# A change to a kernel

A Trainium2 kernel in Tile. Each change is traced through the code before it is run; then its result is given, and at the end why.

## The inputs

From the reference program:

~~~python
D_MODEL = 1024
BATCH = 1
SEQ = 2048
DEPTH = 1
D_MIX = D_MODEL
HEAD_DIM = 64
ATT_WIDTH = D_MIX // 2
N_Q_HEADS = ATT_WIDTH // HEAD_DIM
N_KV_HEADS = 2
Q_WIDTH = N_Q_HEADS * HEAD_DIM
KV_WIDTH = N_KV_HEADS * HEAD_DIM
HY_WIDTH = D_MIX - ATT_WIDTH
HY_ORDER = 2
IN_PROJ_WIDTH = Q_WIDTH + 2 * KV_WIDTH + (HY_ORDER + 1) * HY_WIDTH
D_FF = 4 * D_MODEL
GRID_W = 64
Q_BLOCK = 128
ROPE_THETA = 10000.0
SHORT_CONV = 3
FILTER_EMB = 33
FILTER_HIDDEN = 64
N_DIRS = 2
N_FILT = HY_ORDER * N_DIRS * HY_WIDTH
SHORT_DECAY_PCT = 0.3
LONG_DECAY_PCT = 1.5
DECAY_TARGET = 1e-2
EPS = 1e-6
kernel_name = 'hymba_attn_hyena_encoder'
~~~

The reference program's inputs, by name, type and shape:

~~~text
x: float32 [1, 2048, 1024]
norm1_g: float32 [1, 1024]
w_in: float32 [1, 1024, 2304]
q_norm_g: float32 [1, 64]
k_norm_g: float32 [1, 64]
hy_conv_w: float32 [1, 3, 1536]
hy_conv_b: float32 [1, 1536]
filt_w1: float32 [1, 33, 64]
filt_b1: float32 [1, 64]
filt_w2: float32 [1, 64, 64]
filt_b2: float32 [1, 64]
filt_w3: float32 [1, 64, 64]
filt_b3: float32 [1, 64]
filt_w4: float32 [1, 64, 2048]
filt_freq: float32 [1, 64]
filt_deltas: float32 [1, 2048]
hy_skip_d: float32 [1, 2, 512]
attn_out_g: float32 [1, 512]
hy_out_g: float32 [1, 512]
w_out: float32 [1, 1024, 1024]
norm2_g: float32 [1, 1024]
w_mlp_in: float32 [1, 1024, 4096]
w_mlp_out: float32 [1, 4096, 1024]
final_g: float32 [1024]
~~~

## The kernel

This version passes the check below. Parts that the changes do not touch are left out, as marked.

~~~python
import math
from contextlib import ExitStack
from itertools import chain, islice
import numpy as np
import concourse.bass as bass
import concourse.tile as tile
from concourse import mybir
from concourse.masks import make_identity
F32 = mybir.dt.float32
F32R = mybir.dt.float32r
I32 = mybir.dt.int32
AF = mybir.ActivationFunctionType
ALU = mybir.AluOpType
AX = mybir.AxisListType
PSUM = bass.MemoryType.PSUM
DRAM = bass.MemoryType.DRAM
P = 128
SEQ = 2048
DM = 1024
NT = SEQ // P
ND = DM // P
HD = 64
NQ = 8
NKV = 2
G = NQ // NKV
QW = NQ * HD
HYW = 512
DFF = 4096
NF = DFF // 256
EPS = 1e-6
RSQRT_BITS = float(0x5F3759DF)
def f32(ap):
    return ap.bitcast(F32)
class Ctx:
    pass
def setup(tc, ctx, a):
    nc = tc.nc
    k = Ctx()
    k.nc, k.tc, k.a = nc, tc, a
    k.cpool = ctx.enter_context(tc.tile_pool(name="cpool", bufs=1))
    k.dram = ctx.enter_context(tc.tile_pool(name="dram", bufs=1, space=DRAM))
    k.ident = k.cpool.tile([P, P], F32, name="ident")
    make_identity(nc, k.ident)
    k.identr = k.cpool.tile([P, P], F32R, name="identr")
    nc.vector.tensor_copy(out=k.identr[:], in_=k.ident[:])
    k.norm = k.cpool.tile([P, 4], F32, name="norm")
    aligned(k.cpool, 64)
    k.q_d = k.dram.tile([NQ, P, SEQ], F32, name="q_d")
    k.k_d = k.dram.tile([NKV, 2, P, SEQ], F32, name="k_d")
    k.v_d = k.dram.tile([NT, P, NKV, HD], F32, name="v_d")
    k.aT_d = k.dram.tile([2, DM, SEQ], F32, name="aT_d")
    k.att_d = k.dram.tile([SEQ, QW], F32, name="att_d")
# ... lines 53 to 59 stand in the diff
    k.H_d = k.dram.tile([7, NF, 2, P, 512], F32, name="H_d")
    k.u_d = k.dram.tile([3 * HYW, SEQ], F32, name="u_d")
    return k
def aligned(pool, n):
    pool.tile([P, n // 4], F32, name="gap", bufs=1)
def sbuf(k, name, bufs=1, **kw):
    return k.tc.tile_pool(name=name, bufs=bufs, reuse_waits="tile", **kw)
class Banks:
    def __init__(self, k, name, single, double=()):
        self.bufs = {**dict(single), **dict(double)}
        self.double = dict(double)
        assert sum(self.bufs.values()) + sum(self.double.values()) <= 8
        self.cm = k.tc.tile_pool(name=name, bufs=1, space=PSUM, reuse_waits="tile")
    def __enter__(self):
        self.pool = self.cm.__enter__()
        return self
    def __exit__(self, *e):
        return self.cm.__exit__(*e)
    def get(self, tag, name, dtype=F32):
        shape = [P, 2, 512] if tag in self.double else [P, 512]
        return self.pool.tile(shape, dtype, name=name, tag=tag, bufs=self.bufs[tag])
def rstd_steps(k, pool, ssq, n, width, name, got):
    nc = k.nc
    y = pool.tile([P, width], F32, name=name + "y")
    r = pool.tile([P, width], F32, name=name, bufs=2)
    e = pool.tile([P, width], F32, name=name + "e")
    nc.vector.tensor_scalar(out=y[:], in0=ssq, scalar1=1.0 / n, scalar2=EPS, op0=ALU.mult, op1=ALU.add)
    yield
    nc.scalar.activation(out=e[:], in_=y[:], func=AF.Sqrt)
    yield
    nc.vector.reciprocal(out=r[:], in_=e[:])
    nc.vector.tensor_mul(out=e[:], in0=r[:], in1=r[:])
    nc.vector.scalar_tensor_tensor(out=e[:], in0=e[:], scalar=-0.5, in1=y[:], op0=ALU.mult, op1=ALU.mult)
    nc.vector.scalar_tensor_tensor(out=r[:], in0=e[:], scalar=1.5, in1=r[:], op0=ALU.add, op1=ALU.mult)
    got.append(r)
def rstd_from_root(*args):
    got = []
    pump(rstd_steps(*args, got), 3)
    return got[0]
def spaced(gen, n):
    for i, _ in enumerate(gen):
# ... lines 101 to 111 left out
def in_order(tc):
    e = mybir.EngineType
    return tc.manual_schedule(engines={e.PE, e.DVE, e.Activation, e.Pool})
def pump(gen, n=1):
    for _ in range(n):
        if gen is None or next(gen, "done") == "done":
            return
def mm3(k, out, l_hi, l_lo, r_hi, r_lo, start, stop):
    mm = k.nc.tensor.matmul
    mm(out, l_hi, r_hi, start=start, stop=False)
    mm(out, l_hi, r_lo, start=False, stop=False)
    mm(out, l_lo, r_hi, start=False, stop=stop)
XL, FL = 1, 3
def qkv_proj(k, pa, ps, side):
# ... lines 126 to 131 left out
    nc.scalar.dma_start(out=k.g1[:], in_=a["norm1_g"][0].rearrange("(d p) -> p d", p=P),
                        allow_slow_non_contiguous=True)
# ... lines 134 to 139 left out
    def load_w(c0, c1):
        for d in range(ND):
            raw = pa.tile([P, c1 - c0], F32, name=f"wraw{c0}", bufs=2)
# ... lines 143 to 150 left out
    def normed(t, xt):
        xs = pa.tile([P, DM], F32, name="xs", bufs=XL + 1)
        ssq = pa.tile([P, 1], F32, name="ssq")
        nc.scalar.activation(out=xs[:], in_=xt[:], func=AF.Square, accum_out=ssq[:])
        r = rstd_from_root(k, pa, ssq[:], DM, 1, "rstd")
        nc.scalar.mul(out=xs[:], in_=xt[:], mul=r[:])
        return xs
    def turned(t, xs):
        hi = pa.tile([P, ND, P], F32R, name="ah", bufs=2)
        lo = pa.tile([P, ND, P], F32R, name="al", bufs=2)
        for d0 in range(0, ND, 4):
            tp = ps.get("tp", "tp")
            for d in range(4):
                nc.tensor.transpose(tp[:, d * P:(d + 1) * P], xs[:, (d0 + d) * P:(d0 + d + 1) * P], k.ident[:])
            c = tp[:].rearrange("p (d t) -> p d t", t=P)
            nc.scalar.copy(out=hi[:, d0:d0 + 4], in_=c)
            nc.vector.tensor_sub(out=lo[:, d0:d0 + 4], in0=c, in1=f32(hi[:, d0:d0 + 4]))
        for i, part in enumerate((hi, lo)):
            nc.sync.dma_start(out=k.aT_d[i, :, t * P:(t + 1) * P].rearrange("(d p) t -> p d t", p=P), in_=f32(part[:]))
        return hi, lo
    def project(hi, lo, c0, cw):
        o = ps.get("qk", "qkv")
        for d in range(ND):
            mm3(k, o[:, :cw], hi[:, d], lo[:, d], wh[:, d, c0:c0 + cw], wl[:, d, c0:c0 + cw], d == 0, d == ND - 1)
        return o
    NH = NQ + NKV
    def taken(t, oq, okv):
        y = pa.tile([P, NH, HD], F32, name="y", bufs=2)
        nc.scalar.copy(out=y[:, :NQ], in_=oq[:].rearrange("p (h e) -> p h e", e=HD))
        nc.scalar.copy(out=y[:, NQ:], in_=okv[:, :P].rearrange("p (h e) -> p h e", e=HD))
        v = pa.tile([P, NKV, HD], F32, name="v")
        nc.scalar.copy(out=v[:], in_=okv[:, P:2 * P].rearrange("p (h e) -> p h e", e=HD))
        nc.sync.dma_start(out=k.v_d[t], in_=v[:])
        z = pa.tile([P, NH, HD], F32, name="z", bufs=2)
        nc.scalar.activation(out=z[:, :NQ], in_=oq[:].rearrange("p (h e) -> p h e", e=HD), func=AF.Square)
        nc.scalar.activation(out=z[:, NQ:], in_=okv[:, :P].rearrange("p (h e) -> p h e", e=HD), func=AF.Square)
        cs = pa.tile([P, 2, HD], F32, name="cs", bufs=2)
        nc.sync.dma_start(out=cs[:], in_=a["rope"][t * P:(t + 1) * P])
        for i, s in enumerate((slice(0, NQ), slice(NQ, NH))):
            n = s.stop - s.start
            nc.gpsimd.tensor_mul(out=y[:, s], in0=y[:, s], in1=qkg[:, i:i + 1].to_broadcast([P, n, HD]))
        w = pa.tile([P, NH, HD], F32, name="w", bufs=2)
        nc.gpsimd.tensor_mul(out=w[:], in0=y[:], in1=cs[:, 0:1].to_broadcast([P, NH, HD]))
        return y, z, w, cs
    def norm_rope(t, y, z, w, cs):
        ss = pa.tile([P, NH], F32, name="ss")
# ... lines 197 to 207 left out
        hl = pa.tile([P, NH, 2, HD], F32R, name="hl", bufs=FL)
        nc.scalar.copy(out=hl[:, :, 0], in_=w[:])
# ... lines 210 to 217 left out
    def finish(t, hl, kk, g):
        tp = ps.get("tq", "tq", F32R)
        for h in range(4):
            src = hl[:, 4 * g + h] if g < 2 else kk[:, h // 2, h % 2]
            nc.tensor.transpose(tp[:, h * P:(h + 1) * P], src.rearrange("p a e -> p (a e)"), k.identr[:])
        qs = pa.tile([P, 4, P], F32R, name="qs", bufs=3)
        nc.scalar.copy(out=qs[:], in_=f32(tp[:]).rearrange("p (h t) -> p h t", t=P))
        ts = slice(t * P, (t + 1) * P)
        if g < 2:
            dst = k.q_d[4 * g:4 * g + 4, :, ts].rearrange("h p t -> p h t")
# ... lines 228 to 230 left out
    xt, xs, aT, yz, hl = {}, {}, {}, {}, {}
# ... lines 232 to 269 left out
def u_proj(k, pu, ps):
# ... lines 271 to 273 left out
    H, NB = 512, 4
# ... lines 275 to 292 left out
        raw = pu.tile([P, ND, P], F32, name="uraw", bufs=2)
# ... lines 294 to 309 left out
    for _ in rest:
# ... lines 311 to 355 left out
def load_q(k, n):
# ... lines 357 to 359 left out
    src = k.q_d[kv * G:(kv + 1) * G, :, t * P:(t + 1) * P].rearrange("h p t -> p h t")
# ... lines 361 to 368 left out
def attention(k, a1, ps, side):
# ... lines 370 to 394 left out
        nc.scalar.copy(out=u.q2[HD:], in_=s[HD:].rearrange("p (h t) -> p h t", t=P))
    def weights(u, j):
# ... lines 397 to 430 left out
        nc.vector.reciprocal(out=r, in_=fv[:, :, HD])
# ... lines 432 to 450 left out
    total = NKV * NT * 16
    done = None
    due = 0.0
    pump(side, START)
    for step in range(-AHEAD, total + FIN + 1):
# ... lines 456 to 469 left out
        if len(hold) >= RUN + LAG or step >= total and hold:
            for x in hold[:RUN]:
                weighted(*x)
            if hold[RUN - 1][1] == 15:
                done, end = hold[0][0], step + FIN
            del hold[:RUN]
        if done and step >= end:
            finish(done)
            done = None
# ... lines 479 to 488 left out
FIN = 3
# ... lines 490 to 492 left out
NRAW = 4
def mix_weights(k, pool, part):
    nc, a = k.nc, k.a
    wo, raws = [], []
    for c in range(4):
        r0 = (4 * part + c) * P
        raw = pool.tile([P, DM], F32, name="oraw", tag="raw", bufs=NRAW)
        (nc.scalar if part else nc.sync).dma_start(out=raw[:], in_=a["w_out"][0, r0:r0 + P, :])
        raws.append(raw)
    yield
    for c, raw in enumerate(raws):
        g = k.go[:, 4 * part + c:4 * part + c + 1]
        hi, lo = (k.wa.tile([P, DM], F32R, name="wo", tag="op", bufs=NOP) for _ in range(2))
        nc.scalar.mul(out=hi[:], in_=raw[:], mul=g)
        nc.vector.scalar_tensor_tensor(out=lo[:], in0=raw[:], scalar=g, in1=f32(hi[:]),
                                       op0=ALU.mult, op1=ALU.subtract)
        wo.append((hi, lo))
        yield wo
def mix_setup(k, pool):
    nc, a = k.nc, k.a
    k.go = k.wa.tile([P, 8], F32, name="go")
    nc.scalar.dma_start(out=k.go[:, 0:4], in_=a["attn_out_g"][0].rearrange("(c p) -> p c", p=P),
                        allow_slow_non_contiguous=True)
# ... lines 516 to 524 stand in the diff
    hi = k.wa.tile([P, 4, P], F32R, name="oh", bufs=2)
    lo = k.wa.tile([P, 4, P], F32R, name="ol", bufs=2)
    k.nc.scalar.copy(out=hi[:], in_=src)
    k.nc.vector.tensor_sub(out=lo[:], in0=src, in1=f32(hi[:]))
    return hi, lo
def att_operands(k, ps, t, got):
    nc = k.nc
    ax = k.wa.tile([P, QW], F32, name="mx", bufs=2)
    nc.sync.dma_start(out=ax[:], in_=k.att_d[t * P:(t + 1) * P, :])
    yield
    yield
    sq = k.wa.tile([P, 4, P], F32, name="sq")
    ssq = k.wa.tile([P, 16], F32, name="assq", bufs=2)[:, :1]
    nc.scalar.activation(out=sq[:].rearrange("p c t -> p (c t)"), in_=ax[:], func=AF.Square, accum_out=ssq)
    tp = ps.get("s", "at")
    for c in range(4):
        nc.tensor.transpose(tp[:, c * P:(c + 1) * P], ax[:, c * P:(c + 1) * P], k.ident[:])
# ... lines 542 to 558 stand in the diff
    for c in range(4):
        mm3(k, d[:], hi[:, c], lo[:, c], wo[c][0][:, js], wo[c][1][:, js], c == 0, c == 3)
        yield
    k.nc.vector.scalar_tensor_tensor(out=h, in0=d[:], scalar=r[:], in1=h, op0=ALU.mult, op1=ALU.add)
def att_part(k, pool, ps, ts):
    nc, x = k.nc, k.a["x"][0]
    ops = []
    yield from att_operands(k, ps, ts[0], ops)
    for i, t in enumerate(ts):
        nxt = []
        steps = att_operands(k, ps, ts[i + 1], nxt) if i + 1 < len(ts) else iter(())
        for j in range(2):
            at = slice(t * P, (t + 1) * P), slice(j * 512, (j + 1) * 512)
            h = pool.tile([P, 512], F32, name="h", bufs=HB)
            nc.sync.dma_start(out=h[:], in_=x[at])
            for _ in project(k, ps, j, h[:], k.wo0, *ops):
                pump(steps)
                yield
            nc.sync.dma_start(out=k.h_d[at], in_=h[:])
        ops = nxt
CYCLE = (5, 1), (1, 0), (2, 0), (3, 1), (6, 0), (4, 1), (7, 0)
USES = 1, 2, 6, 7, 5, 3, 4
def products(n):
    return [(i - back, p) for i in range(n + 1) for p, back in CYCLE if 0 <= i - back < n]
def left_sums(engine, s1, s2, s3, s4, a11, a12, a21, a22):
    engine.tensor_add(out=s1, in0=a21, in1=a22)
    engine.tensor_sub(out=s2, in0=s1, in1=a11)
    engine.tensor_sub(out=s3, in0=a11, in1=a21)
    engine.tensor_sub(out=s4, in0=a12, in1=s2)
def right_sums(engine, t1, t2, t3, b11, b12, b22):
    engine.tensor_sub(out=t1, in0=b12, in1=b11)
# ... lines 590 to 663 stand in the diff
    nc, a = k.nc, k.a
    NB = 2 * DFF // 256
    raws, sums, ops, blk = {}, {}, {}, {}
    k.mi = None
    def load(n):
        raws[n] = []
        for i in range(2):
            raw = mo.tile([P, ND, P], F32, name="w1raw", tag="raw", bufs=NRAW)
            f0 = n % (NB // 2) * 256 + i * P
# ... lines 673 to 681 stand in the diff
            t = [k.mi.tile([P, 4, P], F32, name=f"ws{i}", bufs=1 + (i == 3))[:] for i in range(4)]
            q = sums[n][0]
            left_sums(nc.gpsimd if n else nc.vector, *t, q["11"], q["12"], q["21"], q["22"])
            sums[n].update({3: t[3], 5: t[0], 6: t[1], 7: t[2]})
        op = k.wa.tile([P, 2, 4, P], F32R, name="wop", tag="op", bufs=NOP)
        nc.scalar.copy(out=op[:, 0], in_=sums[n][p])
        nc.vector.tensor_sub(out=op[:, 1], in0=sums[n][p], in1=f32(op[:, 0]))
        ops[n, p] = op
        if p == 4 and n + 2 < NB:
            load(n + 2)
    def right(p):
        j = M_SLOT[p]
        nc.sync.dma_start(out=f32(k.ml[j][:]), in_=k.mo_d[j])
        nc.scalar.copy(out=k.mh[j][:], in_=f32(k.ml[j][:]))
        nc.vector.tensor_sub(out=k.ml[j][:], in0=f32(k.ml[j][:]), in1=f32(k.mh[j][:]))
    def tile(name, bufs):
        return k.mi.tile([P, 512], F32, name=name, bufs=bufs)
    def extra(name, tag, bufs):
        return k.wa.tile([P, 512], F32, name=name, tag=tag, bufs=bufs)
    def add(x, u, name="r", bufs=4, t=None):
# ... lines 702 to 704 left out
    def keep(n, p, t):
        half, f = n // (NB // 2), n % (NB // 2)
        nc.sync.dma_start(out=k.H_d[p - 1, f, half], in_=t[:])
    def square(t, vector):
        if vector:
            nc.vector.scalar_tensor_tensor(out=t[:], in0=t[:], scalar=0.0, in1=t[:], op0=ALU.max, op1=ALU.mult)
# ... lines 711 to 773 left out
def mlp_out(k, pool, ps):
# ... lines 775 to 781 left out
    held = {"o": [pool.tile([P, DM], F32, name="o", bufs=4)], "wr": [], "ah": [], "x": [], "bh": [], "ar": []}
    def get(name, shape, bufs, dtype=F32):
        if held[name]:
            return held[name].pop()
        return pool.tile(shape, dtype, name=name, bufs=bufs)
# ... lines 787 to 797 left out
        held[name] = [new()]
# ... lines 799 to 801 left out
        held[name] = [new()]
    x1, x2, hraw, wraw, hops, wops, last = {}, {}, {}, {}, {}, {}, {}
    def load_w(t, r, c, f, queue=nc.sync):
        queue.dma_start(out=t[:], in_=w_out[r, f, :, c * 512:(c + 1) * 512])
        return t
    def load(i):
        p, f = steps[i]
        queue = nc.sync if i else nc.scalar
        hraw[i] = t = raw_h()
        if p == 3:
            t0, kh = f // 2, f % 2
            src = k.H_d[p - 1, 8 * kh:8 * kh + 8, t0 // 4, :, t0 % 4 * P:(t0 % 4 + 1) * P]
            nc.sync.dma_start(out=t[:].rearrange("p (f e) -> p f e", e=P), in_=src.rearrange("f p e -> p f e"))
        else:
            queue.dma_start(out=t[:].rearrange("p (g e) -> p g e", g=2), in_=k.H_d[p - 1, f].rearrange("g p e -> p g e"))
        if p == 1:
            x1[f] = load_w(kept(), 0, 0, f, queue)
        elif p == 6:
            x2[f] = load_w(kept(), 1, 1, f)
            wraw[i] = load_w(raw_w(), 0, 1, f)
        elif p == 4:
            load_w(x2[f], 1, 0, f)
        elif p == 5:
            wraw[i] = load_w(raw_w(), 0, 0, f), load_w(raw_w(), 0, 1, f)
            last[f] = [load_w(raw_w(), 1, 1, f)]
    def split_w(out, src):
        nc.scalar.copy(out=out[0], in_=src)
        nc.vector.tensor_sub(out=out[1], in0=src, in1=f32(out[0]))
    def prepare(i):
        p, f = steps[i]
        raw = hraw.pop(i)
# ... lines 833 to 838 left out
        if p in (1, 7, 2):
            src = (x1 if p == 1 else x2)[f]
        elif p == 6:
            nc.gpsimd.tensor_sub(out=x2[f][:], in0=x2[f][:], in1=wraw.pop(i)[:])
            nc.gpsimd.tensor_add(out=x1[f][:], in0=x1[f][:], in1=x2[f][:])
            src = x1[f]
        elif p == 4:
            src = raw_w()
            nc.gpsimd.tensor_sub(out=src[:], in0=x2[f][:], in1=x1[f][:])
        else:
            b11, src = wraw.pop(i)
# ... lines 850 to 865 left out
    def done(p, t, y):
# ... lines 867 to 869 left out
        if p == 1:
            if t % 2 == 0:
                pair = get("o", [P, DM], 4)
# ... lines 873 to 875 left out
        elif p in (6, 7):
# ... lines 877 to 883 left out
    def final(s, t):
        h = hs[s, t]
        o = get("o", [P, DM], 4)
        ssq = pool.tile([P, 1], F32, name="fs", bufs=2)
# ... lines 888 to 989 left out
def filter_taps(k, f1, ps):
# ... lines 991 to 997 left out
        nc.scalar.copy(out=w4h[:, c], in_=w4[:])
        nc.vector.tensor_sub(out=w4l[:, c], in0=w4[:], in1=f32(w4h[:, c]))
    dl = f1.tile([P, 16], F32, name="dl")
    nc.sync.dma_start(out=dl[:], in_=a["filt_deltas"][0].rearrange("(c p) -> p c", p=P),
                      allow_slow_non_contiguous=True)
# ... lines 1003 to 1006 left out
    first = f1.tile([P, 2, 4], F32, name="first")
    skip = f1.tile([P, 2, 4], F32, name="skip")
    nc.sync.dma_start(out=skip[:], in_=a["hy_skip_d"][0].rearrange("o (c p) -> p o c", p=P),
                      allow_slow_non_contiguous=True)
    for b in range(4):
        s = slice(b * 512, (b + 1) * 512)
        for i in range(2):
            tr = f1.tile([P, 512], F32, name="tr", bufs=2)
            nc.sync.dma_start(out=tr[:], in_=a["trow"][i:i + 1, s].to_broadcast([P, 512]))
            for o in range(2):
                for ct in range(4):
                    ci = o * 8 + i * 4 + ct
                    cs = slice(ct * P, (ct + 1) * P)
                    ex = f1.tile([P, 512], F32, name="ex", bufs=2)
                    nc.scalar.activation(out=ex[:], in_=tr[:], func=AF.Exp, scale=dn[:, ci:ci + 1])
                    d = ps.get("u", "ft")
                    for part, w in enumerate((w4h, w4l)):
                        nc.tensor.matmul(d[:], w[:, o * 2 + i, cs], k.hc[:, i, s], start=part == 0, stop=part == 1)
                    tp = f1.tile([P, 512], F32, name="taps", bufs=3)
                    nc.vector.tensor_mul(out=tp[:], in0=d[:], in1=ex[:])
                    if i == 1 and b == 0:
                        nc.vector.memset(tp[:, 0:1], 0.0)
                    if i == 0 and b == 0:
                        nc.vector.tensor_copy(out=first[:, o, ct:ct + 1], in_=tp[:, 0:1])
                    nc.sync.dma_start(out=k.taps_d[o, cs, i * SEQ + b * 512:i * SEQ + (b + 1) * 512], in_=tp[:])
                    nc.scalar.activation(out=ex[:], in_=tp[:], func=AF.Abs,
                                         accum_out=ab[:, o, ct, 4 * i + b:4 * i + b + 1])
                    yield
    total = f1.tile([P, 2, 4], F32, name="total")
    nc.vector.tensor_reduce(out=total[:], in_=ab[:], axis=AX.X, op=ALU.add)
    nc.vector.tensor_mul(out=skip[:], in0=skip[:], in1=total[:])
    nc.vector.tensor_add(out=first[:], in0=first[:], in1=skip[:])
    for o in range(2):
        nc.sync.dma_start(out=k.taps_d[o, :, 0:1].rearrange("(c p) t -> p c t", p=P), in_=first[:, o].unsqueeze(2),
# ... lines 1041 to 1046 stand in the diff
EDGES = 0, 16
class Tables:
    def __init__(self, k, pool, half):
        self.k, self.pool, self.half = k, pool, half
        self.keys = [*EDGES, *range(1, 16)]
        self.ready = {}
        for _ in EDGES:
            self.ahead()
    def ahead(self):
        if not self.keys:
            return
        nc, half, k1 = self.k.nc, self.half, self.keys.pop(0)
        if k1 in EDGES:
            t = self.pool.tile([P, 2, P], F32, name=f"te{half}", bufs=2)
            nc.sync.dma_start(out=t[:], in_=self.k.a["dft_edges"][half, k1 // 16])
        else:
            t = self.pool.tile([P, 1, P], F32, name=f"tw{half}", bufs=TB)
            nc.sync.dma_start(out=t[:, 0], in_=self.k.a["dft_turns"][half, k1 - 1])
        self.ready[k1] = t
def blocks(ap):
    return ap.rearrange("c t -> (c t)").rearrange("(g p m) -> p g m", p=P, m=P)
class Feed:
    def __init__(self, k, name, table, src, engines, bufs, wait=0):
        self.k, self.engines = k, engines
        self.xb, self.eb = bufs
        self.pool = sbuf(k, name, side="right")
        self.mem = self.pool.__enter__()
        self.table = self.mem.tile([P, table.shape[1]], F32, name="table")
        k.nc.sync.dma_start(out=self.table[:], in_=table)
        self.src = [(blocks(v), gb) for v in src for gb in range(v.shape[0] * v.shape[1] // (4 * P * P))]
        self.limit = len(self.src) - wait
# ... lines 1078 to 1080 left out
    def fill(self, fold=True):
        more = True
        while more:
            more = False
            if self.loaded < self.limit and self.loaded - self.folded < self.xb:
                view, gb = self.src[self.loaded]
# ... lines 1087 to 1095 left out
    def fold(self, x):
        engine = self.engines[self.folded % len(self.engines)](self.k.nc)
        e = self.mem.tile([P, 4, P], F32, name="e", bufs=self.eb)
        back = x[:][:, :, ::-1][:, :, :HF]
        engine.tensor_add(out=e[:, :, :HF], in0=x[:, :, :HF], in1=back)
        engine.tensor_sub(out=e[:, :, HF:], in0=x[:, :, :HF], in1=back)
        return e
    def get(self):
        self.fill()
        self.used += 1
        return self.e.pop(0)
    def close(self):
        self.pool.__exit__(None, None, None)
def unload(k, A, s, n):
    nc = k.nc
    to = A[:, 4 * n:4 * n + 4]
    dst = to.rearrange("p g (k r c) -> p (g k) r c", r=2, c=4)
    src = s[:].rearrange("p (k r c) -> p k r c", r=2, c=4)
    copy, scale = ((nc.scalar.copy, nc.scalar.mul), (nc.vector.tensor_copy, nc.vector.tensor_scalar_mul))[n % 2]
# ... lines 1115 to 1119 left out
def fwd_dft(k, ps, tables, Af, j):
    res = []
    for i, k1 in enumerate(EDGES if j == 0 else (j,)):
        t = tables.ready.pop(k1)
        d = ps.get("x", "X")
# ... lines 1125 to 1127 left out
        res.append((k1, d))
    return res
def taps_ahead(k, ps):
    with sbuf(k, "ft", side="right") as ft:
        yield from filter_taps(k, ft, ps)
    k.feed = Feed(k, "tx", k.a["dft_taps"], [k.taps_d[0], k.taps_d[1]], FOLD, FEED_F)
def filter_dft(k, g1, ps, side):
    nc, a = k.nc, k.a
    A = g1.tile([P, P, P], F32, name="A")[:]
# ... lines 1137 to 1139 left out
    for o in range(2):
        tables = Tables(k, g1, 0)
        for gb in range(32):
            s = ps.get("s", "fs")
            e = k.feed.get()
            for g in range(4):
                nc.tensor.matmul(s[:, g * P:(g + 1) * P], e[:, g], k.feed.table[:], start=True, stop=True)
            unload(k, A, s, gb)
            if o == 0 and 8 <= gb < 16 and gb % 2:
                k.wo0 = next(k.weights)
            if o == 0 and gb >= 24:
                pump(side)
        if o == 0:
# ... lines 1153 to 1159 stand in the diff
            for k1, d in fwd_dft(k, ps, tables, Af, j):
                f = g1.tile([P, 2, HYW], F32, name="F", bufs=3)
                nc.scalar.mul(out=f[:], in_=d[:], mul=rot[:, k1, 0:1])
                for ri in range(2):
                    nc.vector.scalar_tensor_tensor(out=f[:, ri], in0=d[:, 1 - ri], scalar=rot[:, k1, 1 + ri:2 + ri],
                                                   in1=f[:, ri], op0=ALU.mult, op1=ALU.add)
                nc.sync.dma_start(out=k.F_d[o, k1], in_=f[:])
            pump(side, PUMP_F[1])
def vec(nc):
    return nc.vector
# ... lines 1170 to 1183 stand in the diff
        if gb == 8:
            fwd, inv = (Tables(k, c1, half) for half in range(2))
        e = k.feed.get()
        for b in range(2):
            s = ps.get("s", "cs")
            for g in range(2):
                nc.tensor.matmul(s[:, g * 256:(g + 1) * 256], e[:, 2 * b + g], k.feed.table[:], start=True, stop=True)
            unload(k, A, s, 2 * gb + b)
    k.feed.fill()
    def product(k1, d):
        F = c1.tile([P, 2, HYW], F32, name="F", bufs=FB)
        y = F[:]
        nc.sync.dma_start(out=y, in_=k.F_d[o, k1])
        t2 = c1.tile([P, 2, HYW], F32, name="t2", bufs=2)
# ... lines 1198 to 1205 left out
    def put(f, s):
        nc.scalar.copy(out=Af[:, f], in_=s[:].rearrange("p (g c) -> p g c", c=4))
    def inverse(j, ys):
        for i, k1 in enumerate(EDGES if j == 0 else (j,)):
            t, y = inv.ready.pop(k1), ys[i]
            if j == 0:
                s = ps.get("s", "b")
# ... lines 1213 to 1215 left out
                continue
            for ri in range(2):
                s = ps.get("s", "b")
# ... lines 1219 to 1221 left out
    pump(side, PUMP_C[0])
    for j in range(16):
# ... lines 1224 to 1227 left out
        hold.append((j, [product_sums(*x) for x in got]))
        if len(hold) > 2:
            inverse(*hold.pop(0))
        pump(side, PUMP_C[1])
    while hold:
        inv.ahead()
        inverse(*hold.pop(0))
        pump(side, PUMP_C[2])
    def turned(gb):
        b = c1.tile([P, 2, 512], F32, name="b", bufs=2)
        for half in range(2):
            tp = ps.get("s", "bt")
            for g in range(4):
                nc.tensor.transpose(tp[:, g * P:(g + 1) * P], A[:, (4 * gb + g) * 2 + half], k.ident[:])
            nc.scalar.copy(out=b[:, half], in_=tp[:])
# ... lines 1243 to 1270 stand in the diff
    return p, q
def filter_features():
    f = np.float32
    t = np.linspace(0.0, 1.0, SEQ, dtype=f)
    bands = 16
    w = (f(2.0 * math.pi) * np.arange(SEQ, dtype=f) / f(SEQ)).astype(f)
    ang = (w[:, None] * np.linspace(1e-4, bands - 1, bands, dtype=f)[None, :]).astype(f)
    z = np.concatenate([t[:, None], np.cos(ang), -np.sin(ang)], axis=-1).astype(f)
    p, q = filter_positions()
    return (np.ascontiguousarray(np.concatenate([z[p].T, z[q].T], axis=0)),
            np.ascontiguousarray(np.stack([t[p], t[q]])))
# ... lines 1282 to 1284 left out
def dft_tables():
# ... lines 1286 to 1300 left out
    for half in range(2):
# ... lines 1302 to 1308 left out
    at = (np.arange(HF) - 63.5)[:, None]
    turns = np.zeros((2, 15, P, P))
    edges = np.zeros((2, 2, P, 2, P))
    for f in range(17):
        cs, sn = np.cos(at * ang[f]), np.sin(at * ang[f])
# ... lines 1314 to 1324 left out
def rope_table():
    row = np.repeat(np.arange(SEQ // 64, dtype=np.float32), 64)
    col = np.tile(np.arange(64, dtype=np.float32), SEQ // 64)
    half = HD // 2
    inv = np.float32(10000.0) ** (-np.arange(0, half, 2, dtype=np.float32) / np.float32(half))
    inv = inv.astype(np.float32)
    t = np.zeros((SEQ, 2, HD), np.float32)
    for i, pos in enumerate((row, col)):
# ... lines 1333 to 1345 left out
          "attn_out_g", "hy_out_g", "w_out", "norm2_g", "w_mlp_in", "w_mlp_out", "final_g"]
def encoder_layer(tc, a):
    with ExitStack() as ctx:
        k = setup(tc, ctx, a)
        with sbuf(k, "hid") as hid, sbuf(k, "early") as k.early:
            k.hc = hid.tile([P, 2, SEQ], F32R, name="hc")
            with sbuf(k, "p1", 2) as p1, sbuf(k, "f1") as f1:
                with Banks(k, "ps1", {"tp": 2, "qk": 3, "tq": 2, "fl": 1}) as ps:
                    qkv_proj(k, p1, ps, filter_hidden(k, f1, ps))
            with sbuf(k, "at") as at, sbuf(k, "up") as up:
                with Banks(k, "ps2", {"st": 2, "sc": 3, "o": 1, "u": 2}) as ps:
# ... lines 1357 to 1376 stand in the diff
            mlp_out(k, out, ps)
def kernel(**inputs):
    import concourse.bacc as bacc
    from concourse.bass_utils import run_bass_kernel_spmd
    nc = bacc.Bacc("TRN2", target_bir_lowering=False, num_devices=1)
    arrays, a = {}, {}
    given = {n: np.ascontiguousarray(inputs[n]) for n in INPUTS}
    given.update(constants())
    for name, v in given.items():
        arrays[f"in_{name}"] = v
        a[name] = nc.dram_tensor(f"in_{name}", v.shape, mybir.dt.from_np(v.dtype), kind="ExternalInput").ap()
    a["out"] = nc.dram_tensor("out", (1, SEQ, DM), F32, kind="ExternalOutput").ap()
# ... lines 1389 to 1392 left out
~~~

## The check

Each version is built for the chip and then run in the instruction-level simulator with its race detector on. The run must end, and the outputs must be finite and agree with the reference within bounds. A version can fail by a data race, a semaphore race, a deadlock, NaN or inf, wrong values, a read of memory that it has not written, or a refusal by the build. The simulator fills memory that was never written with NaN and refuses most reads of bytes that still belong to an earlier tile. Tile gives a tile its slot at its first write; tiles of one tag take their slots in the order in which the code first writes them, while other ready work may be reordered; a deadlock over slots is found when the kernel is built.

## Change 1, to the kernel above

~~~diff
--- before.py
+++ after.py
@@ -53,7 +53,9 @@
     k.h_d = k.dram.tile([SEQ, DM], F32, name="h_d")
     k.taps_d = k.dram.tile([2, HYW, 2 * SEQ], F32, name="taps_d")
     k.F_d = k.dram.tile([2, 17, P, 2, HYW], F32, name="F_d")
-    k.z_d = [k.dram.tile([HYW, SEQ], F32, name=f"z_d{i}") for i in range(2)]
+    k.z_d = k.dram.tile([HYW, SEQ], F32, name="z_d")
+    k.zp_d = k.dram.tile([2, HYW, SEQ], F32, name="zp_d")
+    k.n2_d = k.dram.tile([HYW], F32, name="n2_d")
     k.uw_d = k.dram.tile([3 * HYW // P, P, 2, ND, P], F32, name="uw_d")
     k.h2_d = k.dram.tile([SEQ, DM], F32, name="h2_d")
     k.mo_d = k.dram.tile([7, P, 4, 512], F32, name="mo_d")
@@ -516,9 +518,8 @@
     nc.scalar.dma_start(out=k.go[:, 4:8], in_=a["hy_out_g"][0].rearrange("(c p) -> p c", p=P),
                         allow_slow_non_contiguous=True)
     nc.vector.tensor_mul(out=k.go[:, 4:8], in0=k.go[:, 4:8], in1=k.norm[:])
-    k.norm2 = k.wa.tile([P, 4], F32, name="norm2")
-    aligned(k.wa, 64)
-    nc.vector.tensor_mul(out=k.norm2[:], in0=k.norm[:], in1=k.norm[:])
+    k.hssq = k.wa.tile([P, NT], F32, name="hssq")
+    aligned(k.wa, 32)
     k.weights = mix_weights(k, pool, 0)
     next(k.weights)
 def operand_parts(k, src):
@@ -542,17 +543,18 @@
     yield
     got.extend(operand_parts(k, tp[:].rearrange("p (c t) -> p c t", t=P)))
     yield from rstd_steps(k, k.wa, ssq, QW, 1, "ar", got)
-def hy_operands(k, ps, t):
-    nc = k.nc
-    hx = k.wa.tile([P, 4, P], F32, name="mx", bufs=2)
-    nc.sync.dma_start(out=hx[:], in_=k.z_d[1][:, t * P:(t + 1) * P].rearrange("(c p) t -> p c t", p=P))
-    sq = k.wa.tile([P, 4, P], F32, name="sq")
-    nc.scalar.activation(out=sq[:], in_=hx[:], func=AF.Square)
-    sp = ps.get("s", "ss")
-    for c in range(4):
-        nc.tensor.matmul(sp[:, 0:1], sq[:, c], k.norm2[:, c:c + 1], start=c == 0, stop=c == 3)
-    r = rstd_from_root(k, k.wa, sp[:, 0:1], QW, 1, "ar")
-    return (*operand_parts(k, hx[:]), r)
+def hy_load(k, n, t):
+    first = n < 2
+    parts = []
+    for i in range(2):
+        name = "mx" if n % 3 == 2 else ("oh", "ol")[i]
+        p = k.wa.tile([P, 4, P], F32R, name=name, bufs=2)
+        src = k.zp_d[i, :, t * P:(t + 1) * P].rearrange("(c p) t -> p c t", p=P)
+        for c in range(4 if first else 1):
+            cs = slice(c, c + 1) if first else slice(0, 4)
+            k.nc.sync.dma_start(out=f32(p[:, cs]), in_=src[:, cs])
+        parts.append(p)
+    return parts
 def project(k, ps, j, h, wo, hi, lo, r):
     d = ps.get("s", "op")
     js = slice(j * 512, (j + 1) * 512)
@@ -590,74 +592,140 @@
     engine.tensor_sub(out=t2, in0=b22, in1=t1)
     engine.tensor_sub(out=t3, in0=b22, in1=b12)
 M_SLOT = {1: 0, 2: 1, 3: 3, 4: 6, 5: 4, 6: 5, 7: 2}
-def mix(k, mo, pool, ps, side, mlp):
+def mix(k, mo, pool, ps, wo, mlp):
     nc, a = k.nc, k.a
     g2 = pool.tile([P, ND], F32, name="g2", bufs=1)
     nc.scalar.dma_start(out=g2[:], in_=a["norm2_g"][0].rearrange("(d p) -> p d", p=P), allow_slow_non_contiguous=True)
     k.mh, k.ml = ([mo.tile([P, 4, 512], F32R, name=f"m{part}{i}", bufs=1) for i in range(7)] for part in "hl")
     order = [(half, i, s) for half in range(2) for i in range(4) for s in range(2)]
     tiles = [8 * half + 4 * s + i for half, i, s in order]
-    weights = mix_weights(k, mo, 1)
-    next(weights)
-    pump(side, 10 ** 6)
-    hx = hy_operands(k, ps, tiles[0])
-    *_, wo = weights
-    def normed(h):
-        m = mo.tile([P, DM], F32, name="m", tag="raw", bufs=NRAW)
-        ssq = pool.tile([P, 1], F32, name="r2s", bufs=2)
-        nc.scalar.activation(out=m[:], in_=h[:], func=AF.Square, accum_out=ssq[:])
-        r2 = rstd_from_root(k, pool, ssq[:], DM, 1, "r2")
-        nc.vector.tensor_scalar_mul(out=m[:], in0=h[:], scalar1=r2[:])
-        return m
-    def turn(half, i, s, m):
+    hr, = k.hr
+    def load(n):
+        u = Ctx()
+        u.n, u.t, u.order = n, tiles[n], order[n]
+        u.parts = hy_load(k, n, u.t)
+        u.h = pool.tile([P, DM], F32, name="h", bufs=3)
+        nc.sync.dma_start(out=u.h[:], in_=k.h_d[u.t * P:(u.t + 1) * P, :])
+        u.d = None
+        return u
+    def products(u, j, cs):
+        if u.d is None:
+            u.d = [ps.get("s", "op") for _ in range(2)]
+        js = slice(j * 512, (j + 1) * 512)
+        for c in cs:
+            mm3(k, u.d[j][:], u.parts[0][:, c], u.parts[1][:, c], wo[c][0][:, js], wo[c][1][:, js], c == 0, c == 3)
+    def added(u, j):
+        js = slice(j * 512, (j + 1) * 512)
+        nc.vector.scalar_tensor_tensor(out=u.h[:, js], in0=u.d[j][:], scalar=hr[:, u.t:u.t + 1], in1=u.h[:, js],
+                                       op0=ALU.mult, op1=ALU.add)
+    def squared(u, j):
+        js = slice(j * 512, (j + 1) * 512)
+        nc.scalar.activation(out=u.m[:, js], in_=u.h[:, js], func=AF.Square, scale=DM ** -0.5,
+                             accum_out=u.ssq[:, j:j + 1])
+    def room(u):
+        u.m = mo.tile([P, DM], F32, name="m", tag="raw", bufs=NRAW)
+        u.ssq = pool.tile([P, 2], F32, name="r2s", bufs=2)
+    def normed(u):
+        nc.sync.dma_start(out=k.h2_d[u.t * P:(u.t + 1) * P, :], in_=u.h[:])
+        y, r, e = (pool.tile([P, 1], F32, name=f"r2{x}", bufs=2) for x in "yre")
+        nc.vector.tensor_scalar(out=y[:], in0=u.ssq[:, 0:1], scalar1=u.ssq[:, 1:2], scalar2=EPS,
+                                op0=ALU.add, op1=ALU.add)
+        nc.scalar.activation(out=e[:], in_=y[:], func=AF.Sqrt)
+        nc.vector.reciprocal(out=r[:], in_=e[:])
+        nc.vector.tensor_mul(out=e[:], in0=r[:], in1=r[:])
+        nc.vector.scalar_tensor_tensor(out=e[:], in0=e[:], scalar=-0.5, in1=y[:], op0=ALU.mult, op1=ALU.mult)
+        nc.vector.scalar_tensor_tensor(out=r[:], in0=e[:], scalar=1.5, in1=r[:], op0=ALU.add, op1=ALU.mult)
+        for j in range(2):
+            js = slice(j * 512, (j + 1) * 512)
+            nc.vector.tensor_scalar_mul(out=u.m[:, js], in0=u.h[:, js], scalar1=r[:])
+    def turned(u):
+        u.tp = ps.get("x", "mt")
+        for c in range(2):
+            for d in range(4):
+                nc.tensor.transpose(u.tp[:, c, d * P:(d + 1) * P], u.m[:, (4 * c + d) * P:(4 * c + d + 1) * P],
+                                    k.ident[:])
+    def taken(u):
+        half, i, s = u.order
         if s == 0:
             k.sa = pool.tile([P, 2, 4, P], F32, name="sa", bufs=2)
         else:
             k.sb = pool.tile([P, 5, 4, P], F32, name="sb", bufs=1)
         b = k.sb if s else k.sa
         for c in range(2):
-            tp = ps.get("s", "mt")
             for d in range(4):
-                nc.tensor.transpose(tp[:, d * P:(d + 1) * P], m[:, (4 * c + d) * P:(4 * c + d + 1) * P], k.ident[:])
-            for d in range(4):
-                nc.scalar.mul(out=b[:, c, d], in_=tp[:, d * P:(d + 1) * P], mul=g2[:, 4 * c + d:4 * c + d + 1])
+                nc.scalar.mul(out=b[:, c, d], in_=u.tp[:, c, d * P:(d + 1) * P], mul=g2[:, 4 * c + d:4 * c + d + 1])
         if s:
-            sa, sb = k.sa, k.sb
-            engine = nc.gpsimd if half and i == 3 else nc.vector
-            right_sums(engine, sb[:, 2], sb[:, 3], sb[:, 0], sa[:, 0], sb[:, 0], sb[:, 1])
-            engine.tensor_sub(out=sb[:, 4], in0=sa[:, 1], in1=sb[:, 3])
-            return half, slice(i * P, (i + 1) * P), [sa[:, 0], sa[:, 1]] + [sb[:, j] for j in range(5)]
-    def keep(half, cs, ops):
-        for j, x in enumerate(ops):
+            sums(half, i, k.sa, k.sb)
+    def sums(half, i, sa, sb):
+        cs = slice(i * P, (i + 1) * P)
+        ops = [sa[:, 0], sa[:, 1], sb[:, 0], sb[:, 1], sb[:, 2], sb[:, 3], sb[:, 4]]
+        engine = nc.gpsimd if half and i == 3 else nc.vector
+        def keep(j):
             if half:
-                nc.sync.dma_start(out=k.mo_d[j, :, :, cs], in_=x)
-                continue
-            nc.scalar.copy(out=k.mh[j][:, :, cs], in_=x)
-            (nc.gpsimd if j in MIX_POOL else nc.vector).tensor_sub(out=k.ml[j][:, :, cs], in0=x,
+                nc.sync.dma_start(out=k.mo_d[j, :, :, cs], in_=ops[j])
+                return
+            nc.scalar.copy(out=k.mh[j][:, :, cs], in_=ops[j])
+            (nc.gpsimd if j in MIX_POOL else nc.vector).tensor_sub(out=k.ml[j][:, :, cs], in0=ops[j],
                                                                    in1=f32(k.mh[j][:, :, cs]))
-    late, done = [], None
-    for n, t in enumerate(tiles):
-        h = pool.tile([P, DM], F32, name="h", bufs=2)
-        nc.sync.dma_start(out=h[:], in_=k.h_d[t * P:(t + 1) * P, :])
+        jobs.append(lambda: engine.tensor_sub(out=sb[:, 2], in0=sb[:, 0], in1=sa[:, 0]))
+        jobs.append(lambda: engine.tensor_sub(out=sb[:, 3], in0=sb[:, 1], in1=sb[:, 2]))
+        jobs.append(lambda: engine.tensor_sub(out=sb[:, 0], in0=sb[:, 1], in1=sb[:, 0]))
+        jobs.append(lambda: engine.tensor_sub(out=sb[:, 4], in0=sa[:, 1], in1=sb[:, 3]))
+        for j in (4, 0, 5, 1, 6, 2, 3):
+            jobs.append(lambda j=j: keep(j))
+    def work(n):
+        for _ in range(min(n, len(jobs))):
+            jobs.pop(0)()
+    jobs = []
+    queue = [load(0), load(1)]
+    old = older = None
+    for n in range(NT):
+        u = queue.pop(0)
+        if n + 2 < NT:
+            queue.append(load(n + 2))
         if n == NT - 2:
             next(mlp)
-        cur = hx
-        if n + 1 < NT:
-            hx = hy_operands(k, ps, tiles[n + 1])
-        for j in range(2):
-            pump(project(k, ps, j, h[:, j * 512:(j + 1) * 512], wo, *cur), 10)
-        nc.sync.dma_start(out=k.h2_d[t * P:(t + 1) * P, :], in_=h[:])
-        due, done = done, None
-        if len(late) == ML:
-            done = turn(*late.pop(0))
-        late.append((*order[n], normed(h)))
-        if due:
-            keep(*due)
+        if n == 0:
+            v = queue[0]
+            for w in (u, v):
+                for j in range(2):
+                    products(w, j, (0, 1, 2))
+            for j in range(2):
+                products(u, j, (3,))
+        elif n == 1:
+            for j in range(2):
+                products(u, j, (3,))
+        elif n < NT - 1:
+            for j in range(2):
+                products(u, j, range(4))
+        else:
+            for c in range(4):
+                for j in range(2):
+                    products(u, j, (c,))
+        if old:
+            added(old, 1)
+            squared(old, 1)
+            work(1)
+            normed(old)
+            if older:
+                taken(older)
+            turned(old)
+        room(u)
+        if n < NT - 1:
+            added(u, 0)
+            squared(u, 0)
+            work(5)
+        older, old = old, u
     next(mlp)
-    for x in late:
-        done = turn(*x)
-    keep(*done)
-ML = 1
+    for j in range(2):
+        added(old, j)
+        squared(old, j)
+    normed(old)
+    taken(older)
+    work(99)
+    turned(old)
+    taken(old)
+    work(99)
 MIX_POOL = 4, 5, 6
 LEAD = 5
 def mlp_in(k, mo, ps):
@@ -673,9 +741,9 @@
             nc.sync.dma_start(out=raw[:], in_=a["w_mlp_in"][0, :, f0:f0 + P].rearrange("(d p) f -> p d f", p=P))
             raws[n].append(raw)
     def prepare(n, p):
+        if p == 6 and n == 0:
+            load(1)
         if p == 1:
-            if n == 0:
-                load(1)
             q = {f"{r + 1}{c + 1}": raws[n][r][:, 4 * c:4 * c + 4] for r in range(2) for c in range(2)}
             sums[n] = {1: q["11"], 2: q["12"], 4: q["22"], 0: q}
         if p == 6:
@@ -1041,6 +1109,8 @@
                           allow_slow_non_contiguous=True)
     nc.vector.tensor_mul(out=k.norm[:], in0=total[:, 0], in1=total[:, 1])
     nc.vector.reciprocal(out=k.norm[:], in_=k.norm[:])
+    nc.vector.tensor_mul(out=total[:, 0], in0=k.norm[:], in1=k.norm[:])
+    nc.sync.dma_start(out=k.n2_d.rearrange("(c p) -> p c", p=P), in_=total[:, 0], allow_slow_non_contiguous=True)
 TB = 3
 FEED_F, FEED_C, HB = (6, 5), (3, 4), 3
 HF = P // 2
@@ -1153,7 +1223,7 @@
             k.feed.fill()
         else:
             k.feed.close()
-            k.feed = Feed(k, "ux", a["dft_data"], [k.u_d[0:HYW], k.z_d[0]], (gps,), FEED_C, 16)
+            k.feed = Feed(k, "ux", a["dft_data"], [k.u_d[0:HYW], k.z_d], (gps,), FEED_C, 16)
         pump(side, PUMP_F[0])
         for j in range(16):
             tables.ahead()
@@ -1170,14 +1240,28 @@
 def gps(nc):
     return nc.gpsimd
 FOLD = gps, vec, gps, gps
-PUMP_F = 6, 1
+PUMP_F = 6, 2
 FB = 6
 FOLD_C = 8
-PUMP_C = 4, 1, 3, 0
+PUMP_C = 4, 1, 3, 1
+def hy_sums(k, cz):
+    nc = k.nc
+    n2 = cz.tile([P, HYW // 8], F32, name="n2")
+    src = k.n2_d.rearrange("(g c) -> c g", c=8)
+    for c in range(8):
+        nc.scalar.dma_start(out=n2[c * NT:(c + 1) * NT], in_=src[c:c + 1].to_broadcast([NT, HYW // 8]),
+                            allow_slow_non_contiguous=True)
+    mask = cz.tile([P, NT], F32, name="mask")
+    nc.vector.tensor_reduce(out=mask[:], in_=k.ident[:].rearrange("p (c j) -> p j c", j=NT), axis=AX.X, op=ALU.add)
+    sel = cz.tile([P, HYW // 8, NT], F32, name="sel")
+    nc.vector.tensor_mul(out=sel[:], in0=mask[:].unsqueeze(1).to_broadcast([P, HYW // 8, NT]),
+                         in1=n2[:].unsqueeze(2).to_broadcast([P, HYW // 8, NT]))
+    nc.vector.memset(k.hssq[:], 0.0)
+    return sel
 def conv(k, o, c1, ps, side):
     nc, a = k.nc, k.a
     gate = blocks(k.u_d[(o + 1) * HYW:(o + 2) * HYW])
-    dst = blocks(k.z_d[o])
+    dst = [blocks(k.zp_d[i]) for i in range(2)] if o else [blocks(k.z_d)]
     A = c1.tile([P, P, P], F32, name="A")[:]
     Af = by_freq(A)
     for gb in range(16):
@@ -1243,28 +1327,62 @@
         return b[:].rearrange("p h (g q m) -> p h q g m", q=2, m=HF)
     d4 = c1.tile([P, 2, 2, P], F32, name="d4")
     nc.sync.dma_start(out=d4[:], in_=a["idft"])
+    if o:
+        k.feed.close()
+        cz_pool = sbuf(k, "cz", side="right")
+        cz = cz_pool.__enter__()
+        sel = hy_sums(k, cz)
+        weights = mix_weights(k, cz, 1)
+        next(weights)
+    squares = []
+    def ssq_add(to, gb, z2):
+        for g in range(4):
+            nc.tensor.matmul(to[:, :NT], z2[:, g], sel[:, 4 * gb + g], start=g == 0, stop=g == 3)
+        nc.vector.tensor_add(out=k.hssq[:], in0=to[:, :NT], in1=k.hssq[:])
     nxt = turned(0)
     for gb in range(16):
         cur = nxt
         if gb < 15:
             nxt = turned(gb + 1)
-        pump(side, PUMP_C[3] * (gb % 2))
+        if o and gb < 11:
+            pump(side, 10 ** 6 if gb == 10 else PUMP_C[3])
         both = c1.tile([P, 2, HYW], F32, name="both", tag="F", bufs=FB)
         gx, y = (both[:, i].rearrange("p (g m) -> p g m", m=P) for i in range(2))
         nc.sync.dma_start(out=gx, in_=gate[:, 4 * gb:4 * gb + 4])
-        yo = ps.get("x", "yo")[:, 0].rearrange("p (q g m) -> p q g m", q=2, m=HF)
+        pair = ps.get("x", "yo")
+        yo = pair[:, 0].rearrange("p (q g m) -> p q g m", q=2, m=HF)
         for q in range(2):
             for half in range(2):
                 nc.tensor.matmul(yo[:, q], d4[:, q, half], cur[:, half, q], start=half == 0, stop=half == 1)
+        if len(squares) > 1:
+            ssq_add(pair[:, 1], *squares.pop(0))
         odd = c1.tile([P, 2, HYW], F32, name="odd", tag="t2", bufs=2)[:, 0, :4 * HF].rearrange("p (g m) -> p g m", m=HF)
         nc.scalar.copy(out=odd, in_=yo[:, 1])
         nc.vector.tensor_add(out=y[:, :, :HF], in0=yo[:, 0], in1=odd)
         nc.vector.tensor_sub(out=y[:, :, ::-1][:, :, :HF], in0=yo[:, 0], in1=odd)
         nc.gpsimd.tensor_mul(out=gx, in0=y, in1=gx)
-        nc.sync.dma_start(out=dst[:, 4 * gb:4 * gb + 4], in_=gx)
         if o == 0:
+            nc.sync.dma_start(out=dst[0][:, 4 * gb:4 * gb + 4], in_=gx)
             k.feed.limit += 1
             k.feed.fill(gb >= FOLD_C)
+            continue
+        nc.scalar.activation(out=y, in_=gx, func=AF.Square)
+        squares.append((gb, y))
+        hl = cz.tile([P, 2, 4, P], F32R, name="zp", bufs=2)
+        nc.gpsimd.tensor_copy(out=hl[:, 0], in_=gx)
+        nc.vector.tensor_sub(out=hl[:, 1], in0=gx, in1=f32(hl[:, 0]))
+        for i in range(2):
+            nc.sync.dma_start(out=dst[i][:, 4 * gb:4 * gb + 4], in_=f32(hl[:, i]))
+        if gb > 10:
+            k.wo1 = next(weights, None) or k.wo1
+    if not o:
+        return
+    pair = ps.get("x", "yo")
+    for i, x in enumerate(squares):
+        ssq_add(pair[:, i], *x)
+    k.hr = []
+    pump(rstd_steps(k, k.wa, k.hssq[:], QW, NT, "hr", k.hr), 3)
+    cz_pool.__exit__(None, None, None)
 def filter_positions():
     p = np.arange(SEQ)
     q = (SEQ - p) % SEQ
@@ -1357,20 +1475,20 @@
                     taps = taps_ahead(k, ps)
                     attention(k, at, ps, chain(islice(spaced(taps, 1), 16), mixed(taps, MA, u_proj(k, up, ps), MB)))
         with sbuf(k, "wa") as k.wa:
-            with sbuf(k, "hp") as hp, Banks(k, "ps3", {"s": 4}, {"x": 2}) as ps:
-                side = att_part(k, hp, ps, list(range(NT)))
-                with sbuf(k, "fd") as fd:
-                    mix_setup(k, fd)
-                    with in_order(tc):
-                        filter_dft(k, fd, ps, side)
-                with sbuf(k, "cv") as cv, in_order(tc):
-                    conv(k, 0, cv, ps, side)
-                    conv(k, 1, cv, ps, side)
-                k.feed.close()
+            with Banks(k, "ps3", {"s": 4}, {"x": 2}) as ps:
+                with sbuf(k, "hp") as hp:
+                    side = att_part(k, hp, ps, list(range(NT)))
+                    with sbuf(k, "fd") as fd:
+                        mix_setup(k, fd)
+                        with in_order(tc):
+                            filter_dft(k, fd, ps, side)
+                    with sbuf(k, "cv") as cv, in_order(tc):
+                        conv(k, 0, cv, ps, side)
+                        conv(k, 1, cv, ps, side)
                 with sbuf(k, "mo") as mo:
                     mlp = mlp_in(k, mo, ps)
-                    with sbuf(k, "mx") as mx:
-                        mix(k, mo, mx, ps, side, mlp)
+                    with sbuf(k, "mx") as mx, in_order(tc):
+                        mix(k, mo, mx, ps, k.wo1, mlp)
                     with sbuf(k, "mi") as k.mi:
                         pump(mlp)
         with sbuf(k, "out") as out, Banks(k, "ps5", {"y": 8}) as ps:
~~~

### Trace

1. The hunks, in order.
   - setup: `z_d` becomes one tile; `zp_d` [2,512,2048] and `n2_d` [512] are new.
   - mix_setup: `norm2` goes; `hssq` [P,16] and a smaller gap.
   - `hy_operands` becomes `hy_load` (tags mx, oh, ol).
   - `mix` is rewritten: tags s, x, raw, h, sa, sb, a `jobs` list.
   - `mlp_in`: `load(1)` moves from p 1 to p 6.
   - filter_taps: writes `n2_d`.
   - PUMP values; `hy_sums`; conv's tail with pool `cz`, the squares and the split to `zp_d`.
   - encoder_layer: `hp` closes before `mo`; `mix` runs under `in_order`.

2. Does `n2_d` reach `sel` in the right layout? `total[:, 0]` is [P,4], channel c*128+p, written through `"(c p) -> p c"`, after both norm lines have read `total`. `hy_sums` reads `"(g c) -> c g", c=8`: partitions 16c..16c+15 get n2[8g+c]. `blocks` maps 128*128 elements per g, that is 8 channels of 2048, so partition p holds channel 8g+p//16 and time (p%16)*128+m. These agree. The mask sums ident over c in p = c*16+j, giving 1 where p%16 == j. So out[m,j] sums n2*z² over channels for token j*128+m, which is what `hr[:, u.t:u.t+1]` needs. Eight 16-row writes cover all 128 partitions of `n2`.

3. Is every square added once? At gb the list pops only if it holds two: gb 2 pops 0, gb 8 pops 6, gb 15 pops 13. The last two go to `pair[:, 0]` and `pair[:, 1]`. `hssq` is memset in `hy_sums` first. `sel[:, 4 * gb + g]` ends at 63. The y of gb lives in a `both` of tag F with 6 slots and is read at gb+2; gb+6 is the first reuse. All 16 are counted.

4. Banks: `pair` is [P,2,512] fp32, two banks. yo uses bank 0, the sum bank 1, each with its own start, so neither group's clearing reaches the other: the Trainium skill's PSUM page limits a `first_mm` clear to one 2 KiB bank. The adding instruction has one PSUM input (`to`) and one SBUF input. The operands `z2` and `sel` are both F32.

5. `gx` and `y`: the gate is multiplied in place on Pool, then Square writes y after Pool read it; Tile orders this WAR. The hi part is a Pool copy to F32R, the lo a DVE subtraction, and Pool touches no PSUM. The bytes that reach `zp_d` are already F32R-rounded, so loading them through `f32(p)` keeps the operands consistent.

6. Is `k.feed` closed too early? Its limit starts at 32-16 and conv 0 raises it 16 times; conv 1 gets 16 blocks at its head, before the close. `cz` then sits alone on the right. It takes raw 4*4096 + sel 4096 + zp 2*4096 + about 320 = 28992 bytes, against the feed's 3*2048 + 4*2048 plus a table. The total cannot be formed: NOP is unseen.

7. Op slots: the new `mix_weights(k, cz, 1)` only loads raws at its first next. Its op tiles are written at gb 11 to 14, after `pump(side, 10 ** 6 if gb == 10 ...)` has issued every reader of wo0. At gb 15 `next(weights, None)` gives None and `or k.wo1` keeps the list. No in-order wait points at a later reader.

8. `hy_load` slots: n=0 and 1 take oh/ol, n=2 both mx, n=3 and 4 oh/ol, n=5 mx. load(n+2) at trip n takes the slots of n-1, whose products were issued a trip earlier. The tile h has 3 slots: h(n+2) needs h(n-1), last read by the h2_d store issued later in trip n, on the same sync queue. Can that lock? `in_order` names PE, DVE, Activation and Pool only, so the store, ready first, may go ahead of the waiting load; no head of the four ordered queues needs h(n+2) in trip n. It closes.

9. Tag s: n=0 opens 2 tiles for u and 2 for v, all 4. Their last products come at n=0 and n=1. n=2 needs tile 0's two, read by `added(u, 0)` at n=0 and `added(old, 1)` at n=1, both earlier. n=15 likewise needs 13's, read at 13 and 14. Tag x: `turned(old)` follows `taken(older)`, with two slots.

10. Tag raw, 4 slots: at n=14 `next(mlp)` comes before m14, with m13 still live. If it loads n=0's two raws, as the printed `load` suggests, w, w, m13, m14 fill four; m15 takes m13's, freed by `turned(13)` in trip 14. `load(1)` now waits for p 6, which needs `k.mi`, still None during `mix`, so it cannot fall between. CYCLE gives (0,6) before (1,1), so raws[1] exist in time. The body of mlp_in's yields is left out.

11. Jobs: taken(1) runs at n=3 and queues 11; work(5) leaves 6, n=4 does 1+5, 0 left. taken(3) at n=5 then writes the single sb after all readers are issued. n=15: taken(13) queues 11, no work(5); after the loop `work(99)` empties them before `taken(15)`. The four subtractions equal `right_sums` with t1=sb2, t2=sb3, t3=sb0: sb0-sa0, sb1-sb2, sb1-sb0, then sa1-sb3. The order matters for sb0, overwritten third, after t1 reads it. Correct.

12. The norm: Square with scale 1024**-0.5 in two halves, summed plus EPS, Sqrt, reciprocal, one Newton step: the same formula. Tile 15 skips its early half and gets both after the loop. The m values are overwritten from h after the squares, in order.

13. Removed: `hx`'s on-the-fly norm and `hp` in mix. All h_d rows are stored by gb 10 of conv 1, before mix loads them, and DRAM tiles are tracked. Space in mix: hp's 3*2048 goes and one h of 4096 comes; `hr` tiles add 256 bytes in wa.

14. No step leads to a failure. Riskiest new access: the h load that waits on a later sync store, closed by the engine set in `in_order`, which omits the sync queue. Remaining doubt: the space of `cz` and the unseen yields of mlp_in. A pass is forecast.

Verdict before the run: it passes the check (chance of passing: 74 in 100).

### Result

The version passed the check. It also gave the right result on a Trainium2 chip.

## Why change 1 passed

A near version deadlocked:

~~~text
DeadlockException: Deadlock detected!
Tile m_17180 (needed by I-17182, InstActivation from kernel.py::626) is waiting for a slot of tag 'raw' of pool 'mo' (bufs=4); all of that tag's slots are held by w1raw_17013, w1raw_17015, w1raw_17143, w1raw_17145.
If the tiles on a line above must be live at the same time, raise bufs= for their tag or give some of them another tag.
  line 1506, in kernel: with tile.TileContext(nc) as tc:
~~~

From that version to this one:

~~~diff
--- before.py
+++ after.py
@@ -620,10 +620,10 @@
                                        op0=ALU.mult, op1=ALU.add)
     def squared(u, j):
-        if j == 0:
-            u.m = mo.tile([P, DM], F32, name="m", tag="raw", bufs=NRAW)
-            u.ssq = pool.tile([P, 2], F32, name="r2s", bufs=2)
         js = slice(j * 512, (j + 1) * 512)
         nc.scalar.activation(out=u.m[:, js], in_=u.h[:, js], func=AF.Square, scale=DM ** -0.5,
                              accum_out=u.ssq[:, j:j + 1])
+    def room(u):
+        u.m = mo.tile([P, DM], F32, name="m", tag="raw", bufs=NRAW)
+        u.ssq = pool.tile([P, 2], F32, name="r2s", bufs=2)
     def normed(u):
         nc.sync.dma_start(out=k.h2_d[u.t * P:(u.t + 1) * P, :], in_=u.h[:])
@@ -711,4 +711,5 @@
                 taken(older)
             turned(old)
+        room(u)
         if n < NT - 1:
             added(u, 0)
@@ -741,7 +742,7 @@
             raws[n].append(raw)
     def prepare(n, p):
+        if p == 6 and n == 0:
+            load(1)
         if p == 1:
-            if n == 0:
-                load(1)
             q = {f"{r + 1}{c + 1}": raws[n][r][:, 4 * c:4 * c + 4] for r in range(2) for c in range(2)}
             sums[n] = {1: q["11"], 2: q["12"], 4: q["22"], 0: q}
~~~

The place most easily broken is tag `raw`: four slots shared by `m` and `w1raw`. Tile 15 skips the early half (`if n < NT - 1:`), so the first write of its `m` is `squared(old, 0)`, after the second `next(mlp)`. The `load(0)` pair, m13 and m14 fill four slots at trip 14, and `turned(13)` and `turned(14)` free two by trip 15. One must still be free at that late write.

The line that keeps it so is `if p == 6 and n == 0:` before `load(1)`. The `ws` tiles of p 6 need `k.mi`, which is None during `mix`.

In the near version `load(1)` stood under p 1. The message shows four `w1raw` tiles holding every slot while `m_17180` waits at an activation in `squared`; likely m15, which it does not name. The weight blocks are released only by `mlp_in` work that the code issues later and that here waits in turn for tile 15's, so the wait cannot end.

`room(u)` moves the `tile()` call earlier. By the stated rule the slot comes at the first write, so the moved load decides; neither edit was run alone.

The kernel before the change also had `load(1)` under p 1. There `late.append((*order[n], normed(h)))` wrote the last `m` inside the loop, before the second `next(mlp)`.

The trace in hindsight. Step 10 decided it: the counts for `raw` hold, and "`load(1)` now waits for p 6" is what the near version lacked. It rested on `mlp_in`'s left-out yields, as it said.

Step 8 is false at "last read by the h2_d store": `normed` reads `u.h` again after it, in two `tensor_scalar_mul` halves. Those belong to the same trip, so its closing argument stands.

Step 2 is false at "both norm lines have read `total`": only the `tensor_mul` reads `total`, and the reciprocal reads `k.norm`. The overwrite of `total[:, 0]` still comes after its last reader, so the step's conclusion stands.

Step 14 named the `h` load as riskiest; the near version's message points to tag `raw`.

The pass settles the doubts on `cz` space, NOP's op slots and the yields for this build.

To carry over. When a change moves a tile's first write past a generator step that allocates from the same tag, recount that tag's slots at that write, not at the `tile()` call. Check that the holders are released by work issued before it, or by later work that does not wait for it.
